# A change to a kernel

A Trainium2 kernel in Tile. Each change is traced through the code before it is run; then its result is given, and at the end why.

## The inputs

From the reference program:

~~~python
D_MODEL = 1024
BATCH = 1
SEQ = 256
DEPTH = 1
PLE_DIM = 256
EPS = 1e-6
GLA_HEADS = 4
GLA_DK = 64
GLA_DV = 128
GLA_LOWRANK = 16
GLA_TAU = 16.0
GLA_CHUNK = 64
DIFF_HEADS = 4
DIFF_DH = 64
DIFF_DV = 2 * DIFF_DH
ROPE_THETA = 500000.0
ROPE_DIM = DIFF_DH // 4
Q_BLOCK = 128
N_GROUPS = 4
EXPERTS_PER_GROUP = 8
N_EXPERTS = N_GROUPS * EXPERTS_PER_GROUP
TOP_K = 2
D_EXPERT = 256
SPLIT_SIZES = (
    GLA_HEADS * GLA_DK,
    GLA_HEADS * GLA_DK,
    GLA_HEADS * GLA_DV,
    GLA_HEADS * GLA_DV,
    GLA_LOWRANK,
    DIFF_HEADS * 2 * DIFF_DH,
    DIFF_HEADS * 2 * DIFF_DH,
    DIFF_HEADS * DIFF_DV,
    D_MODEL,
    D_MODEL,
)
D_IN = sum(SPLIT_SIZES)
kernel_name = "hybrid_gla_diffattn_hmoe_block"
~~~

The reference program's inputs, by name, type and shape:

~~~text
x: float32 [1, 256, 1024]
p: float32 [1, 1, 256, 256]
positions: int32 [1, 256]
attn_norm: float32 [1, 1024]
w_in: float32 [1, 1024, 5136]
w_a2: float32 [1, 16, 256]
b_a: float32 [1, 256]
gla_norm: float32 [1, 128]
lambda_q1: float32 [1, 64]
lambda_k1: float32 [1, 64]
lambda_q2: float32 [1, 64]
lambda_k2: float32 [1, 64]
diff_subln: float32 [1, 128]
w_branch_a: float32 [1, 512, 1024]
w_branch_b: float32 [1, 512, 1024]
w_out: float32 [1, 1024, 1024]
ffn_norm: float32 [1, 1024]
w_router_group: float32 [1, 1024, 4]
b_router_group: float32 [1, 4]
w_router_expert: float32 [1, 1024, 32]
b_router_expert: float32 [1, 32]
w_gate: float32 [1, 32, 1024, 256]
w_up: float32 [1, 32, 1024, 256]
w_down: float32 [1, 32, 256, 1024]
w_ple: float32 [1, 256, 1024]
ple_norm: float32 [1, 1024]
w_ple_gate: float32 [1, 1024, 1024]
final_norm: float32 [1024]
~~~

## The kernel

This version passes the check below. Parts that the changes do not touch are left out, as marked.

~~~python
from contextlib import ExitStack
import numpy as np
import concourse.bass as bass
import concourse.tile as tile
from concourse import mybir
from concourse.masks import make_identity
from concourse._compat import with_exitstack
F32 = mybir.dt.float32
F32R = mybir.dt.float32r
BF16 = mybir.dt.bfloat16
I32 = mybir.dt.int32
U32 = mybir.dt.uint32
AF = mybir.ActivationFunctionType
ALU = mybir.AluOpType
AX = mybir.AxisListType
PSUM = bass.MemoryType.PSUM
P = 128
T = 256
NT = T // P
D = 1024
KC = D // P
EPS = 1e-6
LAMBDA_INIT = 0.2
NEG = -3.0e38
NE = 32
CAP = 32
NQ = NE // 4
FE = 256
NSLOT = 22
NFREE = NSLOT - 11
ROWS = 4
EVERY = 3
W1, W2 = 4, 3
SG = 54
LG0, LG1, LG2 = 1, 1, 1
LATE = 2
WARM = 1, 2, 2, 2
LAG = 7
DUM1, DUM2, DUM3 = 2, 3, 0
C_GQK, C_GV, C_GR, C_AL = 0, 512, 1024, 1536
C_DQ, C_DK, C_DV, C_GA, C_GB = 1552, 2064, 2576, 3088, 4112
class Ordered:
    def __init__(self, tc, engine):
        self.tc, self.engine, self.on = tc, engine, True
    def __getattr__(self, name):
        def call(*args, **kwargs):
            ins = getattr(self.engine, name)(*args, **kwargs)
            return self.tc.keep_in_program_order(ins) if self.on else ins
        return call
@with_exitstack
def kernel_body(
    ctx, tc, x, p, positions, attn_norm, w_in, w_a2, b_a, gla_norm,
    lambda_q1, lambda_k1, lambda_q2, lambda_k2, diff_subln,
    w_branch_a, w_branch_b, w_out, ffn_norm, w_router_group, b_router_group,
    w_router_expert, b_router_expert, w_gate, w_up, w_down, w_ple, ple_norm,
    w_ple_gate, final_norm, out,
):
    nc = tc.nc
    w_in, w_a2, w_branch_a, w_branch_b, w_out = w_in[0], w_a2[0], w_branch_a[0], w_branch_b[0], w_out[0]
    w_gate, w_up, w_down, w_ple, w_ple_gate = w_gate[0], w_up[0], w_down[0], w_ple[0], w_ple_gate[0]
    xs, outs = x[0], out[0]
    cst = ctx.enter_context(tc.tile_pool(name="cst", bufs=1))
    slots = ctx.enter_context(tc.tile_pool(name="slots", bufs=1))
    psa = ctx.enter_context(tc.tile_pool(name="psa", bufs=4, space=PSUM))
    psb = ctx.enter_context(tc.tile_pool(name="psb", bufs=4, space=PSUM))
    stage, ext = ExitStack(), []
    wst = stage.enter_context(tc.tile_pool(name="wst", bufs=3))
    def slot(k, shape, dtype, name):
        return (ext[0] if k == NSLOT else slots).tile([P] + shape, dtype, tag=f"S{k}", name=name)
    def acc_bank(name):
        return psa.tile([P, 512], F32, tag="pa", name=name)
    def bank(name):
        return psb.tile([P, 512], F32, tag="pb", name=name)
    V, A, E, Y, Q = (Ordered(tc, e) for e in (nc.vector, nc.scalar, nc.tensor, nc.sync, nc.gpsimd))
    def col(t, a):
        return a[:, t:t + 1]
    xh = cst.tile([P, NT, D], F32, name="xh")
    tmp = slot(9, [2048], F32, "tmp")
    early = slot(6, [2048], F32, "early")
    xsq, g_attn, invf = early[:, 0:D], early[:, 1024:1032], early[:, 1032:1040]
    ang, rnd, tmpa = [early[:, 1080 + 16 * i:1096 + 16 * i].rearrange("p (t j) -> p t j", t=NT) for i in range(3)]
    posT, lsum = early[:, 1072:1074], early[:, 1074:1076]
    av, vecs = tmp[0:KC, 1664:1792], tmp[0:10, 1536:1664]
    posi, posf = tmp[0:NT, 1280:1408].bitcast(I32), tmp[0:NT, 1408:1536]
    wa2, alT = tmp[:, 1024:1280], tmp[:, 1792:2048]
    babc = tmp[:, 0:256]
    lams = tmp[:, 256:512].rearrange("p (i n) -> p i n", i=4)
    rts = tmp[:, 512:1024].rearrange("p (i h n) -> p i h n", i=4, h=16)
    def load_x(t, n):
        Y.dma_start(xh[:, t, n * 512:(n + 1) * 512], xs[t * P:(t + 1) * P, n * 512:(n + 1) * 512])
    load_x(0, 0)
    Y.dma_start(av, attn_norm[0].rearrange("(k p) -> k p", p=P))
    load_x(1, 0)
    Q.dma_start(posi, positions[0].rearrange("(t p) -> t p", p=P))
    wr = cst.tile([P, KC, 40], F32, name="wr")
    brt = cst.tile([P, 40], F32, name="brt")
    warm = cst.tile([P, 1], F32, name="warm")
    V.memset(warm, 0.0)
    A.activation(warm, warm, AF.Sin)
# ... lines 100 to 103 left out
    ident = cst.tile([P, P], F32, name="ident")
    make_identity(nc, ident)
    halfpi = cst.tile([P, 1], F32, name="halfpi")
    Q.memset(halfpi, float(np.float32(np.pi / 2)))
    for j in range(8):
        Q.memset(invf[:, j:j + 1], float(np.float32(500000.0 ** (-j / 8.0))))
    msk = slot(10, [4, P], F32, "msk")
    tri, tru, gmask = msk[:, 0, :], msk[:, 1, :], msk[:, 2:4, :]
    Q.memset(tri, 1.0 / 16.0)
    Q.affine_select(tri, tri, pattern=[[1, P]], compare_op=ALU.is_ge, fill=0.0, base=0, channel_multiplier=-1)
    Q.memset(tri[0:64, 64:128], 0.0)
    Q.memset(tru, 1.0 / 16.0)
    Q.affine_select(tru, tru, pattern=[[-1, P]], compare_op=ALU.is_gt, fill=0.0, base=0, channel_multiplier=1)
    Q.memset(tru[64:128, 0:64], 0.0)
    ind = cst.tile([P, 2], F32, name="ind")
# ... lines 119 to 122 left out
    Q.affine_select(gmask, gmask, pattern=[[0, 2], [1, P]], compare_op=ALU.is_ge, fill=0.0, base=0, channel_multiplier=-1)
    Q.memset(gmask[0:64, :, 64:128], 0.0)
    cmask = cst.tile([P, P], F32, name="cmask")
    Q.memset(cmask, 0.0)
    Q.affine_select(cmask, cmask, pattern=[[-1, P]], compare_op=ALU.is_ge, fill=NEG, base=0, channel_multiplier=1)
# ... lines 128 to 130 left out
    iota = cst.tile([P, NE], F32, name="iota")
    Q.iota(iota, pattern=[[1, NE]], base=0, channel_multiplier=0, allow_small_or_imprecise_dtypes=True)
    def rsqrt_steps(y, ss, scale):
        n = y.shape[-1]
        v = cst.tile([P, 8], F32, tag="rs_v", name="rs_v", bufs=2)[:, 0:n]
        a = cst.tile([P, 8], F32, tag="rs_a", name="rs_a", bufs=2)[:, 0:n]
        V.tensor_scalar(v, ss, scale, EPS, ALU.mult, ALU.add)
        yi = y.bitcast(I32)
        V.tensor_scalar(yi, v.bitcast(I32), 1, None, ALU.logical_shift_right)
        V.tensor_scalar(yi, yi, -1.0, float(0x5F3759DF), ALU.mult, ALU.add)
        V.tensor_scalar(v, v, -0.5, None, ALU.mult)
        for _ in range(3):
            yield 1
            if n == 1:
                V.scalar_tensor_tensor(a, y, v, y, ALU.mult, ALU.mult)
            else:
                V.tensor_tensor(a, y, y, ALU.mult)
                V.tensor_tensor(a, a, v, ALU.mult)
            V.scalar_tensor_tensor(y, a, 1.5, y, ALU.add, ALU.mult)
    def rsqrt(ss, n, scale, name):
        y = cst.tile([P, n], F32, tag=f"rs_{name}", name=f"{name}_y")
        for _ in rsqrt_steps(y, ss, scale):
            pass
        return y
    ring = list(range(11, NSLOT)) + [2, 5, 3, 6, 8, 7, 4, 9, 10, 1, 0, NSLOT]
    ring2 = ring[:15] + ring[19:-1]
    tiles = []
    for q in range(NQ):
        tiles += [("gu", q, i) for i in range(8)] + [("d", q, j) for j in range(4) if q < NQ - LATE]
# ... lines 160 to 162 left out
    order = iter(range(len(tiles)))
    def slot_of(i):
        return ring[i] if i < len(ring) else ring2[(i - len(ring)) % len(ring2)]
    halves = []
# ... lines 167 to 191 left out
    def split(hi, lo, src, gain):
        if gain is None:
            return (A.activation(hi, src, AF.Copy),
                    V.tensor_tensor(lo, src, hi.bitcast(F32), ALU.subtract))
        return (A.activation(hi, src, AF.Copy, scale=gain),
                V.scalar_tensor_tensor(lo, src, gain, hi.bitcast(F32), ALU.mult, ALU.subtract))
    xT = [slot(i, [KC, T], F32R, f"xT{i}") for i in range(2)]
    sinT = cst.tile([P, NT, 8], F32, name="sinT")
    cosT = cst.tile([P, NT, 8], F32, name="cosT")
    def wait(n):
        for _ in range(n):
            yield 1
    def small_loads():
        yield from wait(6)
        for dst, src in ((g_exp.rearrange("p (h r) -> p h r", r=ROWS), ffn_norm[0].rearrange("(h p r) -> p h r", p=P, r=ROWS)), (babc, b_a.to_broadcast([P, 256])), (vecs[0:8, :], ffn_norm[0].rearrange("(k p) -> k p", p=P)), (vecs[8:9, :], gla_norm), (vecs[9:10, :], diff_subln),
                         *((lams[:, j, :], l.to_broadcast([P, 64])) for j, l in enumerate((lambda_q1, lambda_k1, lambda_q2, lambda_k2)))):
            yield 1
            Y.dma_start(dst, src)
    def rope_steps():
# ... lines 211 to 213 left out
        pp = bank("pp")
        E.transpose(pp[:, 0:2], posf, ident[0:NT, 0:NT])
        V.tensor_copy(posT, pp[:, 0:2])
        for t in range(NT):
            Q.tensor_scalar(ang[:, t, :], invf, posT[:, t:t + 1], None, ALU.mult)
        MAGIC = 12582912.0
        Q.tensor_scalar(rnd, ang, float(np.float32(1.0 / (2 * np.pi))), MAGIC, ALU.mult, ALU.add)
        Q.tensor_scalar(rnd, rnd, MAGIC, None, ALU.subtract)
        c1 = 201.0 / 32.0
        c2 = 253.0 / 131072.0
        c3 = float(np.float32(2 * np.pi - c1 - c2))
        for c in (c1, c2, c3):
            Q.tensor_scalar(tmpa, rnd, -c, None, ALU.mult)
            Q.tensor_tensor(ang, ang, tmpa, ALU.add)
        Q.tensor_scalar(ang, ang, 3.1415925, -3.1415925, ALU.min, ALU.max)
        yield from wait(W2)
        A.activation(sinT, ang, AF.Sin)
        A.activation(ang, ang, AF.Abs)
        A.activation(cosT, ang, AF.Sin, scale=-1.0, bias=halfpi)
        yield 1
    pv = bank("pv")
    E.transpose(pv[:, 0:8], av, ident[0:8, 0:8])
    V.tensor_copy(g_attn, pv[:, 0:8])
    xps = {}
    def x_transposed(q):
        for t in range(NT):
            xps[q, t] = bank(f"pxT{t}{q}")
            for j in range(4):
                E.transpose(xps[q, t][:, j * P:(j + 1) * P], xh[:, t, (4 * q + j) * P:(4 * q + j + 1) * P], ident)
    def x_parts(k, ts=range(NT)):
        q, j = k // 4, k % 4
        if (q, 0) not in xps:
            x_transposed(q)
        for t in ts:
            split(xT[0][:, k, t * P:(t + 1) * P], xT[1][:, k, t * P:(t + 1) * P], xps[q, t][:, j * P:(j + 1) * P], g_attn[:, k:k + 1])
    scr = cst.tile([P, P], BF16, name="scr")
    ssx = cst.tile([P, NT], F32, name="ssx")
    rstd = []
    ready = []
    def until(what):
        while what not in ready:
            yield 1
    def x_norm():
        yield from wait(4)
        for t in range(NT):
            yield 1
            A.activation(xsq, xh[:, t, :], AF.Square, accum_out=ssx[:, t:t + 1])
        rstd.append(cst.tile([P, NT], F32, name="rstd"))
        yield 1
        yield from rsqrt_steps(rstd[0], ssx, 1.0 / D)
        yield 1
        A.activation(gqk[0], gqk_acc[0], AF.Copy, scale=col(0, rstd[0]))
        V.tensor_scalar(gqk[1], gqk_acc[1], col(1, rstd[0]), None, ALU.mult)
        ready.append("rstd")
    units, raws, parts, fill = [], {}, {}, list(range(NFREE))
    back, side = lanes = [[], []]
    def raw_load(i):
        if i < len(units) and i not in raws and i not in parts and i >= state["i"]:
            src, kc, n, name = units[i][0]
            raws[i] = wst.tile([P, kc, n], F32, tag="w_raw", name=f"{name}_r", bufs=4)
            Y.dma_start(raws[i], src.rearrange("(k p) n -> p k n", p=P))
    def part(i):
        if i < len(units) and i not in parts:
            src, kc, n, name = units[i][0]
            if i == 0:
                x_parts(0, [0])
            elif i < KC:
                x_parts(i)
            if units[i][3]:
                parts[i] = [wst.tile([P, kc, n], F32R, tag=f"w_{c}", name=f"{name}_{c}") for c in "hl"]
# ... lines 284 to 288 left out
    def step(n=1, lane=0):
        for _ in range(n):
            gens = lanes[lane]
            while gens:
                try:
                    waits[lane] = next(gens[0]) or 2
                    break
                except StopIteration:
                    gens.pop(0)
    def both(*gens):
        gens = list(gens)
        while gens:
            for g in list(gens):
                try:
                    next(g)
                except StopIteration:
                    gens.remove(g)
            yield 1
    def run(upto):
        while state["i"] < upto:
            i = state["i"]
            for a in range(5):
                raw_load(i + a)
                if a < 3:
                    part(i + a)
            units[i][1](parts.pop(i))
            state["i"] = i + 1
            part(i + 3)
            raw_load(i + 5)
            if units[i][2]:
                units[i][2]()
            for lane in range(2):
                waits[lane] -= 1
                if waits[lane] <= 0:
                    waits[lane] = 2
                    step(lane=lane)
            if i >= KC and i % EVERY == EVERY - 1:
                if fill and not halves:
                    fill.pop()
                    refill(whole=False)
                if halves:
                    Y.dma_start(*halves.pop(0))
    state = {"i": 0}
    waits = [2, 2]
    def mm3(acc, a, b, first, last):
        E.matmul(acc, a[0], b[0], start=first, stop=False)
        E.matmul(acc, a[1], b[0], start=False, stop=False)
        E.matmul(acc, a[0], b[1], start=False, stop=last)
    def stream(aT, nk, w, c0, name, done, mk=acc_bank):
        acc = []
        def emit(k):
            def f(ws):
                if k == 0:
                    acc.extend(mk(f"{name}_{t}") for t in range(NT))
                for t in range(NT):
                    mm3(acc[t], [a[:, k, t * P:(t + 1) * P] for a in aT], [w_[:, 0, :] for w_ in ws], k == 0, k == nk - 1)
            return f
        for k in range(nk):
            units.append(((w[k * P:(k + 1) * P, c0:c0 + 512], 1, 512, f"{name}_{k}"), emit(k),
                          (lambda: done(acc)) if k == nk - 1 else None, True))
    def proj(c0, dst, name, then=None):
        def done(acc):
            for t in range(NT):
                A.activation(dst[t], acc[t], AF.Copy, scale=col(t, rstd[0]))
            if then is not None:
                back.append(then())
        stream(xT, KC, w_in, c0, name, done)
    gq = slot(2, [4, 512], F32, "gq")
    gqk, gv = [gq[:, t, :] for t in range(NT)], [gq[:, 2 + t, :] for t in range(NT)]
    glc = slot(5, [2048], F32, "glc")
    xl = glc[:, 0:512].rearrange("p (t n) -> p t n", t=NT)
    la = glc[:, 512:1024].rearrange("p (t n) -> p t n", t=NT)
    eb = glc[:, 1024:1792].rearrange("p (i n) -> p i n", i=3)
    ke = glc[:, 1792:2048]
    gqk_acc = []
    stream(xT, KC, w_in, C_GQK, "gqk", gqk_acc.extend)
    for i in range(2):
        raw_load(i)
    for t in range(NT):
        load_x(t, 1)
    gains = cst.tile([P, 10], F32, name="gains")
    g_ffn, g_gla = gains[:, 0:8], gains[:, 8:9]
    g_exp = cst.tile([P, KC], F32, name="g_exp")
    g_diff = cst.tile([P, 1], F32, name="g_diff")
    nlam = cst.tile([P, 1], F32, name="nlam")
    def small_steps():
        pv = bank("pv2")
        E.transpose(pv[:, 0:10], vecs, ident[0:10, 0:10])
        V.tensor_copy(gains, pv[:, 0:10])
        V.tensor_scalar(g_diff, gains[:, 9:10], 1.0 - LAMBDA_INIT, None, ALU.mult)
        V.tensor_tensor(lams[:, 0::2, :], lams[:, 0::2, :], lams[:, 1::2, :], ALU.mult)
        V.tensor_reduce(lsum, lams[:, 0::2, :], AX.X, ALU.add)
        yield 1
        A.activation(lsum, lsum, AF.Exp)
        V.tensor_tensor(nlam, lsum[:, 1:2], lsum[:, 0:1], ALU.subtract)
        V.tensor_scalar(nlam, nlam, LAMBDA_INIT, None, ALU.subtract)
        yield 1
# ... lines 386 to 388 left out
    def forget(k0):
        def f(ws):
            if k0 == 0:
                pal.append(bank("pal"))
            for c in range(2):
                for k in range(4):
                    E.matmul(pal[0][32 * k:32 * k + 32, 0:T], ws[:, k, 0:32], xT[c][:, k0 + k, :].bitcast(F32),
                             start=k0 == c == 0, stop=k0 > 0 and c == 1)
            if k0:
                V.tensor_copy(alT, pal[0][:, 0:T])
        return f
    def log_gate():
        yield from until("rstd")
        for t in range(NT):
            pl = bank(f"pl{t}")
            E.matmul(pl[:, 0:256], alT[:, t * P:(t + 1) * P], wa2, start=True, stop=True)
            V.scalar_tensor_tensor(xl[:, t, :], pl[:, 0:256], col(t, rstd[0]), babc, ALU.mult, ALU.add)
        V.scalar_tensor_tensor(la, xl, -1.0, xl, ALU.mult, ALU.max)
        A.add_instruction(mybir.InstLoadActFuncSet(name=nc.get_next_instruction_name(), act_func_set_id=6))
        yield LG0
        A.activation(la, la, AF.Exp, scale=-1.0)
        yield LG1
        A.activation(la, la, AF.Ln, bias=1.0)
# ... lines 412 to 423 left out
    decT = cst.tile([P, 2, 2 * NT], F32, name="decT")
# ... lines 425 to 428 left out
    ssa = cst.tile([P, NT, 4], F32, name="ssa")
# ... lines 430 to 483 left out
            def intra(h, c=None):
                r = slice(0, P) if c is None else slice(64 * c, 64 * c + 64)
                E.matmul(po[r, h * P:(h + 1) * P], attT[t][:, h, r], gv[t][:, h * P:(h + 1) * P], start=h == 0,
                                 stop=h == 3 and c not in cs)
# ... lines 488 to 505 left out
    ssb = cst.tile([P, NT, 4], F32, name="ssb")
# ... lines 507 to 520 left out
    def diff_steps():
# ... lines 522 to 533 left out
        mx = cst.tile([P, NT, 8], F32, name="mx")
        sm = cst.tile([P, NT, 8], F32, name="sm")
# ... lines 536 to 556 left out
        def exps(t):
            for hc in range(8):
                A.activation(ss[t][:, hc, :], ss[t][:, hc, :], AF.Exp, scale=0.125, bias=mx[:, t, hc:hc + 1], accum_out=sm[:, t, hc:hc + 1])
                if hc % 2:
                    yield 1
        def weights(t):
            s = ss[t]
            V.reciprocal(sm[:, t], sm[:, t])
            V.tensor_scalar(sm[:, t, 4:8], sm[:, t, 4:8], nlam, None, ALU.mult)
            for h in range(4):
                V.tensor_scalar(s[:, 4 + h, :], s[:, 4 + h, :], sm[:, t, 4 + h:5 + h], None, ALU.mult)
                V.scalar_tensor_tensor(s[:, h, :], s[:, h, :], sm[:, t, h:h + 1], s[:, 4 + h, :], ALU.mult, ALU.add)
                yield 1
# ... lines 570 to 602 left out
    def gate_r(acc):
        for t in range(NT):
            A.activation(sr[t], acc[t], AF.Copy, scale=col(t, rstd[0]))
        back.append(head_steps(1))
    def gate_r_steps():
        sgr.append(slot(7, [NT, 512], F32, "sgr"))
        for t in range(NT):
            yield 1
            A.activation(sgr[0][:, t, :], sr[t], AF.Sigmoid)
    def gate_ab(b, n):
        def done(acc):
            if b == n == 0:
                side.append(gate_r_steps())
                side.append(head_steps(0))
            for t in range(NT):
                A.activation(sg[t][:, b, n * 512:(n + 1) * 512], acc[t], AF.Sigmoid, scale=col(t, rstd[0]))
        return done
    oTs, sgr = {}, []
    def head_steps(b):
        o, ss = ((oa, ssa), (ob, ssb))[b]
        r = cst.tile([P, 4 * NT], F32, name=f"ro{b}")
        yield from rsqrt_steps(r, ss.rearrange("p t h -> p (t h)"), 1.0 / P)
        for t in range(NT):
            (Q, V)[b].tensor_tensor(o[t], o[t], r[:, 4 * t:4 * t + 4].unsqueeze(2).to_broadcast([P, 4, P]), ALU.mult)
            if b == 0:
                Q.tensor_tensor(o[t], o[t], sr[t].rearrange("p (h v) -> p h v", h=4), ALU.mult)
                Q.tensor_tensor(o[t], o[t], sgr[0][:, t, :].rearrange("p (h v) -> p h v", h=4), ALU.mult)
            yield 1
        if b == 0:
            yield 5
        oT = slot((7, 4)[b], [2, 4, T], F32R, f"oT{b}")
        oTs[b] = oT
        for t in range(NT):
            pt = bank(f"poT{t}{b}")
            for h in range(4):
                E.transpose(pt[:, h * P:(h + 1) * P], o[t][:, h, :], ident)
            sl = [oT[:, i, :, t * P:(t + 1) * P] for i in range(2)]
            split(sl[0], sl[1], pt.rearrange("p (h t) -> p h t", h=4), (g_gla, g_diff)[b])
            yield 2 - b
    stream(xT, KC, w_in, C_GR, "gr", gate_r)
    for n in range(2):
        for b in range(2):
            stream(xT, KC, w_in, (C_GA, C_GB)[b] + n * 512, f"sg{b}{n}", gate_ab(b, n))
    run(SG)
    A.activation(warm, warm, AF.Sigmoid)
    run(len(units) - 12)
    Q.memset(wr[:, :, 4:8], 0.0)
    Q.memset(brt[:, 4:8], NEG)
    Y.dma_start(wr[:, :, 0:4], w_router_group[0].rearrange("(k p) g -> p k g", p=P))
    Y.dma_start(wr[:, :, 8:40], w_router_expert[0].rearrange("(k p) g -> p k g", p=P))
    Q.tensor_tensor(wr, wr, g_ffn.unsqueeze(2).to_broadcast([P, KC, 40]), ALU.mult)
    Y.dma_start(brt[:, 0:4], b_router_group.to_broadcast([P, 4]))
    Y.dma_start(brt[:, 8:40], b_router_expert.to_broadcast([P, NE]))
    run(len(units) - 4)
    for lane in (1, 0):
        while lanes[lane]:
            step(lane=lane)
    fill.extend(range(2))
    mT = []
    def branch(b, n):
        def done(acc):
            for t in range(NT):
                sl = sg[t][:, b, n * 512:(n + 1) * 512]
                V.tensor_tensor(sl, acc[t], sl, ALU.mult)
            if b == 1:
                back.append(merge_steps(n))
        return done
    def merge_steps(n):
        if n == 0:
            mT.extend(slot(i, [KC, T], F32R, f"mT{i}") for i in range(2))
        for t in range(NT):
            sl = sg[t][:, 0, n * 512:(n + 1) * 512]
            V.tensor_tensor(sl, sl, sg[t][:, 1, n * 512:(n + 1) * 512], ALU.add)
        yield 3
        for t in range(NT):
            pt = bank(f"pmT{t}{n}")
            for j in range(4):
                k = 4 * n + j
                E.transpose(pt[:, j * P:(j + 1) * P], sg[t][:, 0, k * P:(k + 1) * P], ident)
            sl = [mT[i][:, 4 * n:4 * n + 4, t * P:(t + 1) * P] for i in range(2)]
            split(sl[0], sl[1], pt.rearrange("p (k t) -> p k t", k=4), None)
            yield
        if n == 1:
            fill.extend(range(2))
    for n in range(2):
        for b, w in enumerate((w_branch_a, w_branch_b)):
            stream([oTs[b][:, i] for i in range(2)], 4, w, n * 512, f"y{b}{n}", branch(b, n), (acc_bank, bank)[n * b])
    accw = []
    def out_unit(k, n):
        def f(ws):
            if k == 0 and n == 0:
                accw.extend([acc_bank(f"wo{m}_{t}") for m in range(2)] for t in range(NT))
            if k == KC - 1 and n == 0:
                accw.append(ws)
                return
            ms = [(n, ws)] if k < KC - 1 else [(0, accw.pop()), (1, ws)]
            for t in range(NT):
                for m, w in ms:
                    mm3(accw[t][m], [a[:, k, t * P:(t + 1) * P] for a in mT], [w_[:, 0, :] for w_ in w], k == 0, k == KC - 1)
        return f
    for k in range(KC):
        for n in range(2):
            units.append(((w_out[k * P:(k + 1) * P, n * 512:(n + 1) * 512], 1, 512, f"wo{n}_{k}"), out_unit(k, n),
                          (lambda: fill.extend(range(2))) if (k, n) == (1, 1) else None, True))
    run(len(units))
    while back:
        step()
    ss2 = cst.tile([P, NT, 2], F32, name="ss2")
    ph1 = {}
    def h1_half(t, n):
        sl = xh[:, t, n * 512:(n + 1) * 512]
        V.tensor_tensor(sl, accw[t][n], sl, ALU.add)
        ph1[t, n] = bank(f"ph1T{t}{n}")
        for j in range(4):
            k = 4 * n + j
            E.transpose(ph1[t, n][:, j * P:(j + 1) * P], xh[:, t, k * P:(k + 1) * P], ident)
    def h1_square(t, n):
        A.activation(accw[t][n], xh[:, t, n * 512:(n + 1) * 512], AF.Square, scale=1.0 / 32, accum_out=ss2[:, t, n:n + 1])
    for t in range(NT):
        for n in range(2):
            h1_half(t, n)
# ... lines 724 to 726 left out
    ext.append(ctx.enter_context(tc.tile_pool(name="ext", bufs=1)))
    refill(3 + len(fill))
    del fill[:]
    Y.on = False
    wk = ctx.enter_context(tc.tile_pool(name="wk", bufs=1))
    misc = wk.tile([P, D], F32, name="misc")
    hTb, pwb, hsb = misc[:, 0:512].rearrange("p (a s) -> p a s", a=4), misc[:, 512:768], misc[:, 768:1024]
    wrf = wr.rearrange("p k n -> p (k n)")
    late_s = []
    def xg_tile(name):
        return wk.tile([P, KC, P], F32, tag="xg", name=name)
    def ys_tile(q):
        if q < 2:
            return wk.tile([P, D], F32, tag="xg", name=f"ys{q}")
        if not late_s:
            late_s.append(slot(NSLOT, [4, 512], F32, "late"))
        return late_s[0][:, 0:2, :].rearrange("p a b -> p (a b)")
    onesb = wk.tile([P, P], BF16, name="onesb")
    Q.memset(onesb, 1.0)
    trib = scr
    Q.affine_select(trib, onesb, pattern=[[1, P]], compare_op=ALU.is_ge, fill=0.0, base=0, channel_multiplier=-1)
    def transposed(dst, t, name):
        for q in range(2):
            pt = bank(f"{name}{t}{q}")
            for j in range(4):
                k = 4 * q + j
                E.transpose(pt[:, j * P:(j + 1) * P], xh[:, t, k * P:(k + 1) * P], ident)
            V.tensor_tensor(dst[:, 4 * q:4 * q + 4, :], pt.rearrange("p (k t) -> p k t", k=4),
                                    g_ffn[:, 4 * q:4 * q + 4].unsqueeze(2).to_broadcast([P, 4, P]), ALU.mult)
    lg = wk.tile([P, NT, 40], F32, name="lg")
    Mb = wk.tile([P, NT, NE], BF16, name="Mb")
    comb = wrf[:, 0:64].rearrange("p (t e) -> p t e", t=NT)
    rk = wk.tile([P, NT, NE], F32, name="rk")
    h1T = [xg_tile("h1T0"), misc.rearrange("p (k s) -> p k s", k=KC)]
    prs = [acc_bank(f"pr{t}") for t in range(NT)]
    rstd2 = wk.tile([P, NT], F32, name="rstd2")
    mhalf = wk.tile([P, 1], F32, name="mhalf")
    Q.memset(mhalf, -0.5)
    def inv_root(y, ms):
        V.scalar_tensor_tensor(y, ms[0], EPS, ms[1], ALU.add, ALU.add)
        Q.tensor_tensor(y, y, mhalf, ALU.pow)
    for t in range(NT):
# ... lines 769 to 774 left out
        inv_root(col(t, rstd2), (ss2[:, t, 0:1], ss2[:, t, 1:2]))
        for k in range(KC):
            E.matmul(prs[t][:, 0:40], h1T[t][:, k, :], wr[:, k, :], start=k == 0, stop=k == KC - 1)
    def sm(shape, name, dt=F32):
        return wk.tile([P] + shape, dt, name=f"r_{name}")
# ... lines 780 to 782 left out
    pk = bank("pk")
    dfs, pqs, pgs = {}, {}, {}
    def one_hot(q, t):
        if q not in dfs:
            dfs[q] = wk.tile([P, NT, 4, CAP], BF16, tag="df", name=f"df{q}")
            pqs[q] = wk.tile([P, NT, 4 * CAP], F32, tag="pq", name=f"pq{q}")
        df = dfs[q][:, t]
        yield V.tensor_tensor(df, rk[:, t, 4 * q:4 * q + 4].unsqueeze(2).to_broadcast([P, 4, CAP]),
                              iota[:, 0:CAP].unsqueeze(1).to_broadcast([P, 4, CAP]), ALU.subtract)
        yield V.tensor_scalar(pqs[q][:, t, :], df.rearrange("p e s -> p (e s)"), 1.0, col(t, rstd2), ALU.is_equal, ALU.mult)
    def gather(q, t):
        if q not in pgs:
            pgs[q] = [bank(f"pxg{q}{kk}") for kk in range(2)]
        for kk in range(2):
            for j in range(4):
                E.matmul(pgs[q][kk][:, j * P:(j + 1) * P], xh[:, t, kk * 512 + j:(kk + 1) * 512:ROWS], pqs[q][:, t, :],
                         start=t == 0 and j == 0, stop=t == NT - 1 and j == 3)
                yield 1
    def route(t):
        yield V.scalar_tensor_tensor(lg[:, t, :], prs[t][:, 0:40], col(t, rstd2), brt, ALU.mult, ALU.add)
        yield V.max(g8[:, t, :], lg[:, t, 0:8])
        yield V.max_index(gi8[:, t, :], g8[:, t, :], lg[:, t, 0:8])
        yield V.tensor_tensor(pen[:, t, :], iota[:, 0:4], gi8[:, t, 0:1].to_broadcast([P, 4]), ALU.not_equal)
        yield V.scalar_tensor_tensor(em[:, t, :].rearrange("p (g j) -> p g j", g=4), pen[:, t, :].unsqueeze(2).to_broadcast([P, 4, 8]),
                                     NEG, lg[:, t, 8:40].rearrange("p (g j) -> p g j", g=4), ALU.mult, ALU.add)
        yield V.max(e8[:, t, :], em[:, t, :])
        yield V.max_index(ei8[:, t, :], e8[:, t, :], em[:, t, :])
        yield V.tensor_tensor(oh[:, t], iota.unsqueeze(1).to_broadcast([P, 2, NE]), ei8[:, t, 0:2].unsqueeze(2).to_broadcast([P, 2, NE]),
                              ALU.is_equal)
        yield V.tensor_tensor(Mb[:, t, :], oh[:, t, 0, :], oh[:, t, 1, :], ALU.add)
        sl = pk[:, t * NE:(t + 1) * NE]
        for u in range(t):
            E.matmul(sl, onesb, Mb[:, u, :], start=u == 0, stop=False)
        E.matmul(sl, trib, Mb[:, t, :], start=t == 0, stop=True)
        ready.append(f"pk{t}")
        keep_warm((DUM2, DUM3)[t])
        yield V.tensor_tensor(rk[:, t, :], sl, Mb[:, t, :], ALU.mult)
        yield from one_hot(0, t)
        for i, _ in enumerate(gather(0, t)):
            if i:
                yield from until("pk1")
    def keep_warm(n):
        idle = bank("idle") if n else None
        for _ in range(n):
            E.matmul(idle[:, 0:P], ident, ident, start=True, stop=True)
    keep_warm(DUM1)
    routes = [route(t) for t in range(NT)]
# ... lines 830 to 835 left out
    def late():
# ... lines 837 to 840 left out
        for t in range(NT):
            A.activation(gex, lg[:, t, 0:8], AF.Exp, bias=ngm[:, t, :], accum_out=gp[:, t:t + 1])
            A.activation(pe[:, t, :], e8[:, t, 0:2], AF.Exp, bias=nem[:, t, :], accum_out=pw[:, t:t + 1])
        V.tensor_tensor(pw, pw, gp, ALU.mult)
        V.reciprocal(pw, pw)
        V.tensor_tensor(pe, pe, pw.unsqueeze(2).to_broadcast([P, NT, 2]), ALU.mult)
        V.tensor_tensor(oh, oh, pe.unsqueeze(3).to_broadcast([P, NT, 2, NE]), ALU.mult)
        V.tensor_tensor(comb, oh[:, :, 0, :], oh[:, :, 1, :], ALU.add)
    def counts():
        pc = bank("pc")
        for t in range(NT):
            E.matmul(pc[:, 0:NE], onesb, Mb[:, t, :], start=t == 0, stop=t == NT - 1)
        cmax = wk.tile([P, 1], F32, name="cmax")
        over = wk.tile([P, 1], I32, name="over")
        V.tensor_reduce(cmax, pc[:, 0:NE], AX.X, ALU.max)
        V.tensor_scalar(over, cmax, CAP + 0.5, None, ALU.is_gt)
        return over
    def overflow():
        flag = nc.values_load(counts()[0:1, 0:1], min_val=0, max_val=1)
        with tc.If(flag > 0):
# ... lines 861 to 863 left out
            for t in range(NT):
                transposed(hx[t], t, "ov_x")
            pb4 = [bank(f"ov_p{i}") for i in range(4)]
            wt2 = late_s[0][:, 0, :]
            hT, hh = hTb.rearrange("p (f t) s -> p f (t s)", f=2), hsb
            with tc.For_i(0, NE, 1) as e:
                for k in range(KC):
                    for c, w in enumerate((w_gate, w_up)):
                        Q.dma_start(wt2[:, c * FE:(c + 1) * FE],
                                          w[bass.ds(e, 1), k * P:(k + 1) * P, :].rearrange("e p f -> p (e f)"))
                    for t in range(NT):
                        E.matmul(pb4[t], hx[t][:, k, :], wt2, start=k == 0, stop=k == KC - 1)
                for t in range(NT):
                    A.activation(hh, pb4[t][:, 0:FE], AF.Silu, scale=col(t, rstd2))
                    V.scalar_tensor_tensor(hh, pb4[t][:, FE:], col(t, rstd2), hh, ALU.mult, ALU.mult)
                    V.tensor_scalar(hh, hh, cw[:, t, bass.ds(e, 1)], None, ALU.mult)
                    pt = pb4[2 + t]
                    for f in range(2):
                        E.transpose(pt[:, f * P:(f + 1) * P], hh[:, f * P:(f + 1) * P], ident)
                    V.tensor_copy(hT[:, :, t * P:(t + 1) * P], pt[:, 0:256].rearrange("p (f t) -> p f t", f=2))
                for n in range(2):
                    for f in range(2):
                        Q.dma_start(wt2, w_down[bass.ds(e, 1), f * P:(f + 1) * P, n * 512:(n + 1) * 512]
                                          .rearrange("e p f -> p (e f)"))
                        for t in range(NT):
                            E.matmul(yp[t][n], hT[:, f, t * P:(t + 1) * P], wt2, start=False, stop=False)
    kept = []
    def ple_steps():
        pin_s, rows = slot(ring[15], [4, 512], F32, "pin"), slot(ring[16], [2, D], F32, "rows")
        pin = pin_s[:, 0, :].rearrange("p (t n) -> p t n", t=NT)
        pT = pin_s[:, 1, :].rearrange("p (k t) -> p k t", k=2)
        wpl, ple = slot(ring[17], [2, D], F32, "wpl"), slot(ring[18], [NT, D], F32, "ple")
        Y.dma_start(pin, p[0, 0].rearrange("(t p) n -> p t n", p=P))
        norms = [pin_s[32 * i:32 * i + 1, 2:4, :] for i in range(2)]
        Y.dma_start(norms[0].rearrange("p a b -> p (a b)"), ple_norm)
        Y.dma_start(norms[1].rearrange("p a b -> p (a b)"), final_norm.unsqueeze(0))
        Y.dma_start(wpl, w_ple.rearrange("(k p) n -> p k n", p=P))
        one = cmask[0:64, :]
        Q.memset(one, 1.0)
        yield
        pt = bank("ppT")
        for t in range(NT):
            for k in range(2):
                E.transpose(pt[:, k * T + t * P:k * T + (t + 1) * P], pin[:, t, k * P:(k + 1) * P], ident)
        V.tensor_copy(pT.rearrange("p k t -> p (k t)"), pt)
        yield
        for i in range(2):
# ... lines 911 to 915 left out
        sse = wk.tile([P, NT, 2], F32, name="sse")
# ... lines 917 to 929 left out
    yp = []
# ... lines 931 to 941 left out
        for kk in range(0, KC, 4):
# ... lines 943 to 954 left out
            wts = [wtiles.pop(("gu", q, 4 * h + j)) for j in range(4)]
# ... lines 956 to 964 left out
        hs = hsb
# ... lines 966 to 968 left out
        pt = bank(f"phT{q}")
# ... lines 970 to 996 left out
    for q in range(NQ - LATE):
        experts_in(q)
        hT = hTs[q]
        py = [bank(f"py{q}{n}") for n in range(2)]
# ... lines 1001 to 1011 left out
        if q == 0:
            yp.extend([acc_bank(f"y{t}{n}") for n in range(2)] for t in range(NT))
        for t in range(NT):
            for n in range(2):
                E.matmul(yp[t][n], hT[:, 2 + t, :], ys[:, n * 512:(n + 1) * 512], start=q == 0, stop=q == NQ - LATE - 1)
        if q == 2:
            overflow()
# ... lines 1019 to 1021 left out
    while back:
        step()
    rows, ple = kept
    one1 = wk.tile([P, 1], F32, name="one1")
    Q.memset(one1, 1.0)
    last_h, last_o = misc[:, 0:512], slot(NSLOT, [2 * LATE, P], F32R, "oT_last")
    for c in range(LATE):
        q = NQ - LATE + c
        hTs[q] = last_h[:, c * 256:(c + 1) * 256].rearrange("p (a s) -> p a s", a=2)
        oTs_[q] = last_o[:, 2 * c:2 * c + 2, :]
        wsl[q] = wk.tile([P, 1], F32, name=f"wsl{q}")
    for q in range(NQ - LATE, NQ):
        experts_in(q)
    for t in range(NT):
        for n in range(2):
            sl = xh[:, t, n * 512:(n + 1) * 512]
            V.tensor_tensor(sl, yp[t][n], sl, ALU.add)
    V.on = A.on = E.on = Q.on = True
    h2T = [slot((ring[15], ring[17])[c], [KC, T], F32R, f"h2T{c}") for c in range(2)]
    first = tiles.index(("gu", NQ - 1, 6))
    ysb = wk.tile([P, 2, 2, 256], F32R, tag="xg", name="ys_last")
    pg, wgs = {}, {}
    def outs_of(c, i):
        return [ysb[:, (LATE * i + c) % 2, j, :] for j in range(2)]
    def down(c, i):
        q = NQ - LATE + c
        wt, py = wtiles.pop(("dq", q, i)), bank(f"pyq{c}{i}")
        for f in range(2):
            for e in range(4):
                E.matmul(py[32 * e:32 * e + 32, 0:256], hTs[q][:, f, 32 * e:32 * e + 32], wt[:, 2 * e + f, :],
                         start=f == 0, stop=f == 1)
        split(*outs_of(c, i), py[:, 0:256], None)
    def scatter(c, i):
        if c == 0:
            pzs[i] = bank(f"pz{i}")
        for t in range(NT):
            for j, y in enumerate(outs_of(c, i)):
                E.matmul(pzs[i][:, t * 256:(t + 1) * 256], oTs_[NQ - LATE + c][:, t, :], y,
                         start=c == t == j == 0, stop=c == LATE - 1 and t == j == 1)
        if c == LATE - 1:
            sl = xh[:, :, i * 256:(i + 1) * 256]
            V.tensor_tensor(sl, pzs[i].rearrange("p (t n) -> p t n", t=NT), sl, ALU.add)
    def wg_parts(i):
        raw = wtiles.pop(("wg", 0, i))
        wgs[i] = [slot(slot_of(first + 2 * i + c), [2, D], F32R, f"wg{i}{c}") for c in range(2)]
        for k in range(2):
            A.activation(wgs[i][0][:, k, :], raw[:, k, :], AF.Copy)
        return [lambda k=k: V.tensor_tensor(wgs[i][1][:, k, :], raw[:, k, :], wgs[i][0][:, k, :].bitcast(F32), ALU.subtract)
                for k in range(2)]
    def turn(i):
        pt = bank(f"ph2T{i}")
        for j in range(2):
            for t in range(NT):
                E.transpose(pt[:, j * T + t * P:j * T + (t + 1) * P], xh[:, t, (2 * i + j) * P:(2 * i + j + 1) * P], ident)
        los = wg_parts(i)
        los[0]()
        split(*[h[:, 2 * i:2 * i + 2, :].rearrange("p k t -> p (k t)") for h in h2T], pt, None)
        los[1]()
    def gate(i, k, c, t, n):
        if (t, n) not in pg:
            pg[t, n] = acc_bank(f"pg{t}{n}")
        E.matmul(pg[t, n], h2T[c == 1][:, 2 * i + k, t * P:(t + 1) * P], wgs[i][c == 2][:, k, n * 512:(n + 1) * 512],
                 start=i == k == c == 0, stop=i == 3 and k == 1 and c == 2)
    pzs = {}
# ... lines 1086 to 1090 left out
    for i in range(3):
# ... lines 1092 to 1094 left out
        for count, then in order:
            for _ in range(count):
                gate(*g.pop(0))
            if then:
                then()
    sgs = slot(slot_of(first + 9), [NT, D], F32, "sgs")
    sso = [[wk.tile([P, 1], F32, name=f"sso{t}{j}") for j in range(2 + t)] for t in range(NT)]
    ro = [wk.tile([P, 1], F32, name=f"ro_{t}") for t in range(NT)]
    pieces = [(0, 0, 512, 0), (0, 512, 1024, 1), (1, 0, 512, 0), (1, 512, 768, 1), (1, 768, 1024, 2)]
    def sig(p_):
        t, a, b, j = p_
        A.activation(sgs[:, t, a:b], pg[t, a // 512][:, a % 512:a % 512 + b - a], AF.Sigmoid)
    def mul(p_, engine=V):
        t, a, b, j = p_
        engine.tensor_tensor(sgs[:, t, a:b], sgs[:, t, a:b], ple[:, t, a:b], ALU.mult)
    def add(p_):
        t, a, b, j = p_
        V.tensor_tensor(xh[:, t, a:b], xh[:, t, a:b], sgs[:, t, a:b], ALU.add)
    def square(p_):
        t, a, b, j = p_
        A.activation(pg[t, a // 512][:, a % 512:a % 512 + b - a], xh[:, t, a:b], AF.Square, scale=1.0 / 32, accum_out=sso[t][j])
    def square_v(p_):
        t, a, b, j = p_
        V.scalar_tensor_tensor(pg[0, 0][:, 0:b - a], xh[:, t, a:b], 1.0 / D, xh[:, t, a:b], ALU.mult, ALU.mult,
                               accum_out=sso[t][j])
    def normed(t, n, engine=Q):
        cs = slice(n * 512, (n + 1) * 512)
        engine.tensor_tensor(sgs[:, t, cs], xh[:, t, cs], rows[:, 1, cs], ALU.mult)
    def scaled(t, a, b):
        sl = sgs[:, t, a:b]
        A.activation(sl, sl, AF.Copy, scale=ro[t])
        Y.dma_start(outs[t * P:(t + 1) * P, a:b], sl)
    def finished(t, a, b):
        sl = xh[:, t, a:b]
        V.scalar_tensor_tensor(sl, sl, ro[t], rows[:, 1, a:b], ALU.mult, ALU.mult)
        Y.dma_start(outs[t * P:(t + 1) * P, a:b], sl)
    def root(t):
        if t:
            V.tensor_tensor(sso[t][0], sso[t][0], sso[t][1], ALU.add)
        inv_root(ro[t], (sso[t][0], sso[t][-1]))
    for banks in (((0, 0), (0, 1)), ((1, 0),), ((1, 1),)):
        for c in range(3):
            for t, n in banks:
                for k in range(2):
                    gate(3, k, c, t, n)
    b00, b01, b10, h0, h1 = pieces
    for f, *a in ((sig, b00), (mul, b00), (sig, b01), (mul, b01, Q), (add, b00), (sig, b10), (square, b00), (mul, b10), (normed, 0, 0),
                  (add, b01), (sig, h0), (sig, h1), (square, b01), (add, b10), (mul, h0), (root, 0), (mul, h1), (normed, 0, 1),
                  (add, h0), (square, b10), (add, h1), (scaled, 0, 0, 512), (square, h0), (square_v, h1), (root, 1), (normed, 1, 0, V),
                  (scaled, 0, 512, 1024), (scaled, 1, 0, 512), (finished, 1, 512, 768), (finished, 1, 768, 1024)):
        f(*a)
_INS = ['x', 'p', 'positions', 'attn_norm', 'w_in', 'w_a2', 'b_a', 'gla_norm', 'lambda_q1', 'lambda_k1',
        'lambda_q2', 'lambda_k2', 'diff_subln', 'w_branch_a', 'w_branch_b', 'w_out', 'ffn_norm',
        'w_router_group', 'b_router_group', 'w_router_expert', 'b_router_expert', 'w_gate', 'w_up', 'w_down',
        'w_ple', 'ple_norm', 'w_ple_gate', 'final_norm']
_OUTS = [((1, 256, 1024), 'float32')]
def kernel(**inputs):
# ... lines 1152 to 1158 left out
    for name in _INS:
        a = _np.ascontiguousarray(inputs[name])
        arrays[f"in_{name}_dram"] = a
        args.append(nc.dram_tensor(f"in_{name}_dram", a.shape, _mybir.dt.from_np(a.dtype), kind="ExternalInput").ap())
    for i, (shape, dtype) in enumerate(_OUTS):
        dt = _mybir.dt.from_np(_np.dtype(dtype))
        args.append(nc.dram_tensor(f"out_{i}_dram", shape, dt, kind="ExternalOutput").ap())
# ... lines 1166 to 1171 left out
~~~

## The check

Each version is built for the chip and then run in the instruction-level simulator with its race detector on. The run must end, and the outputs must be finite and agree with the reference within bounds. A version can fail by a data race, a semaphore race, a deadlock, NaN or inf, wrong values, a read of memory that it has not written, or a refusal by the build. The simulator fills memory that was never written with NaN and refuses most reads of bytes that still belong to an earlier tile. Tile gives a tile its slot at its first write; tiles of one tag take their slots in the order in which the code first writes them, while other ready work may be reordered; a deadlock over slots is found when the kernel is built.

## Change 1, to the kernel above

~~~diff
--- before.py
+++ after.py
@@ -67,6 +67,10 @@
     wst = stage.enter_context(tc.tile_pool(name="wst", bufs=3))
     def slot(k, shape, dtype, name):
         return (ext[0] if k == NSLOT else slots).tile([P] + shape, dtype, tag=f"S{k}", name=name)
+    def by_rows(a):
+        return a.rearrange("q (p r) -> q p r", r=ROWS)
+    def by_runs(a):
+        return a.rearrange("q (r p) -> q p r", r=ROWS)
     def acc_bank(name):
         return psa.tile([P, 512], F32, tag="pa", name=name)
     def bank(name):
@@ -75,6 +79,7 @@
     def col(t, a):
         return a[:, t:t + 1]
     xh = cst.tile([P, NT, D], F32, name="xh")
+    xn = slot(NSLOT - 1, [NT, D], F32, "xn")
     tmp = slot(9, [2048], F32, "tmp")
     early = slot(6, [2048], F32, "early")
     xsq, g_attn, invf = early[:, 0:D], early[:, 1024:1032], early[:, 1032:1040]
@@ -87,7 +92,7 @@
     lams = tmp[:, 256:512].rearrange("p (i n) -> p i n", i=4)
     rts = tmp[:, 512:1024].rearrange("p (i h n) -> p i h n", i=4, h=16)
     def load_x(t, n):
-        Y.dma_start(xh[:, t, n * 512:(n + 1) * 512], xs[t * P:(t + 1) * P, n * 512:(n + 1) * 512])
+        Y.dma_start(xn[:, t, n * 512:(n + 1) * 512], xs[t * P:(t + 1) * P, n * 512:(n + 1) * 512])
     load_x(0, 0)
     Y.dma_start(av, attn_norm[0].rearrange("(k p) -> k p", p=P))
     load_x(1, 0)
@@ -239,7 +244,7 @@
         for t in range(NT):
             xps[q, t] = bank(f"pxT{t}{q}")
             for j in range(4):
-                E.transpose(xps[q, t][:, j * P:(j + 1) * P], xh[:, t, (4 * q + j) * P:(4 * q + j + 1) * P], ident)
+                E.transpose(xps[q, t][:, j * P:(j + 1) * P], xn[:, t, (4 * q + j) * P:(4 * q + j + 1) * P], ident)
     def x_parts(k, ts=range(NT)):
         q, j = k // 4, k % 4
         if (q, 0) not in xps:
@@ -257,7 +262,7 @@
         yield from wait(4)
         for t in range(NT):
             yield 1
-            A.activation(xsq, xh[:, t, :], AF.Square, accum_out=ssx[:, t:t + 1])
+            A.activation(xsq, xn[:, t, :], AF.Square, accum_out=ssx[:, t:t + 1])
         rstd.append(cst.tile([P, NT], F32, name="rstd"))
         yield 1
         yield from rsqrt_steps(rstd[0], ssx, 1.0 / D)
@@ -366,6 +371,10 @@
         raw_load(i)
     for t in range(NT):
         load_x(t, 1)
+    for n in range(2):
+        for t in range(NT):
+            cs = slice(n * 512, (n + 1) * 512)
+            Q.tensor_copy(by_runs(xh[:, t, cs]), by_rows(xn[:, t, cs]))
     gains = cst.tile([P, 10], F32, name="gains")
     g_ffn, g_gla = gains[:, 0:8], gains[:, 8:9]
     g_exp = cst.tile([P, KC], F32, name="g_exp")
@@ -648,9 +657,11 @@
     run(len(units) - 12)
     Q.memset(wr[:, :, 4:8], 0.0)
     Q.memset(brt[:, 4:8], NEG)
-    Y.dma_start(wr[:, :, 0:4], w_router_group[0].rearrange("(k p) g -> p k g", p=P))
-    Y.dma_start(wr[:, :, 8:40], w_router_expert[0].rearrange("(k p) g -> p k g", p=P))
-    Q.tensor_tensor(wr, wr, g_ffn.unsqueeze(2).to_broadcast([P, KC, 40]), ALU.mult)
+    for h in range(2):
+        hs = slice(h * 512, (h + 1) * 512)
+        Y.dma_start(wr[:, 4 * h:4 * h + 4, 0:4], w_router_group[0][hs, :].rearrange("(p r) g -> p r g", r=ROWS))
+        Y.dma_start(wr[:, 4 * h:4 * h + 4, 8:40], w_router_expert[0][hs, :].rearrange("(p r) g -> p r g", r=ROWS))
+    Q.tensor_tensor(wr, wr, g_exp.unsqueeze(2).to_broadcast([P, KC, 40]), ALU.mult)
     Y.dma_start(brt[:, 0:4], b_router_group.to_broadcast([P, 4]))
     Y.dma_start(brt[:, 8:40], b_router_expert.to_broadcast([P, NE]))
     run(len(units) - 4)
@@ -710,8 +721,8 @@
     ss2 = cst.tile([P, NT, 2], F32, name="ss2")
     ph1 = {}
     def h1_half(t, n):
-        sl = xh[:, t, n * 512:(n + 1) * 512]
-        V.tensor_tensor(sl, accw[t][n], sl, ALU.add)
+        sl = by_runs(xh[:, t, n * 512:(n + 1) * 512])
+        V.tensor_tensor(sl, by_rows(accw[t][n]), sl, ALU.add)
         ph1[t, n] = bank(f"ph1T{t}{n}")
         for j in range(4):
             k = 4 * n + j
@@ -752,7 +763,7 @@
                 k = 4 * q + j
                 E.transpose(pt[:, j * P:(j + 1) * P], xh[:, t, k * P:(k + 1) * P], ident)
             V.tensor_tensor(dst[:, 4 * q:4 * q + 4, :], pt.rearrange("p (k t) -> p k t", k=4),
-                                    g_ffn[:, 4 * q:4 * q + 4].unsqueeze(2).to_broadcast([P, 4, P]), ALU.mult)
+                                    g_exp[:, 4 * q:4 * q + 4].unsqueeze(2).to_broadcast([P, 4, P]), ALU.mult)
     lg = wk.tile([P, NT, 40], F32, name="lg")
     Mb = wk.tile([P, NT, NE], BF16, name="Mb")
     comb = wrf[:, 0:64].rearrange("p (t e) -> p t e", t=NT)
@@ -795,7 +806,8 @@
             pgs[q] = [bank(f"pxg{q}{kk}") for kk in range(2)]
         for kk in range(2):
             for j in range(4):
-                E.matmul(pgs[q][kk][:, j * P:(j + 1) * P], xh[:, t, kk * 512 + j:(kk + 1) * 512:ROWS], pqs[q][:, t, :],
+                k = 4 * kk + j
+                E.matmul(pgs[q][kk][:, j * P:(j + 1) * P], xh[:, t, k * P:(k + 1) * P], pqs[q][:, t, :],
                          start=t == 0 and j == 0, stop=t == NT - 1 and j == 3)
                 yield 1
     def route(t):
@@ -870,7 +882,7 @@
                 for k in range(KC):
                     for c, w in enumerate((w_gate, w_up)):
                         Q.dma_start(wt2[:, c * FE:(c + 1) * FE],
-                                          w[bass.ds(e, 1), k * P:(k + 1) * P, :].rearrange("e p f -> p (e f)"))
+                                          w[bass.ds(e, 1), k // 4 * 512 + k % 4:(k // 4 + 1) * 512:ROWS, :].rearrange("e p f -> p (e f)"))
                     for t in range(NT):
                         E.matmul(pb4[t], hx[t][:, k, :], wt2, start=k == 0, stop=k == KC - 1)
                 for t in range(NT):
@@ -1032,13 +1044,14 @@
         wsl[q] = wk.tile([P, 1], F32, name=f"wsl{q}")
     for q in range(NQ - LATE, NQ):
         experts_in(q)
+    first = tiles.index(("gu", NQ - 1, 6))
+    hn = slot(slot_of(first - 6), [NT, D], F32, "hn")
     for t in range(NT):
         for n in range(2):
-            sl = xh[:, t, n * 512:(n + 1) * 512]
-            V.tensor_tensor(sl, yp[t][n], sl, ALU.add)
+            cs = slice(n * 512, (n + 1) * 512)
+            V.tensor_tensor(by_rows(hn[:, t, cs]), by_rows(yp[t][n]), by_runs(xh[:, t, cs]), ALU.add)
     V.on = A.on = E.on = Q.on = True
     h2T = [slot((ring[15], ring[17])[c], [KC, T], F32R, f"h2T{c}") for c in range(2)]
-    first = tiles.index(("gu", NQ - 1, 6))
     ysb = wk.tile([P, 2, 2, 256], F32R, tag="xg", name="ys_last")
     pg, wgs = {}, {}
     def outs_of(c, i):
@@ -1059,7 +1072,7 @@
                 E.matmul(pzs[i][:, t * 256:(t + 1) * 256], oTs_[NQ - LATE + c][:, t, :], y,
                          start=c == t == j == 0, stop=c == LATE - 1 and t == j == 1)
         if c == LATE - 1:
-            sl = xh[:, :, i * 256:(i + 1) * 256]
+            sl = hn[:, :, i * 256:(i + 1) * 256]
             V.tensor_tensor(sl, pzs[i].rearrange("p (t n) -> p t n", t=NT), sl, ALU.add)
     def wg_parts(i):
         raw = wtiles.pop(("wg", 0, i))
@@ -1072,7 +1085,7 @@
         pt = bank(f"ph2T{i}")
         for j in range(2):
             for t in range(NT):
-                E.transpose(pt[:, j * T + t * P:j * T + (t + 1) * P], xh[:, t, (2 * i + j) * P:(2 * i + j + 1) * P], ident)
+                E.transpose(pt[:, j * T + t * P:j * T + (t + 1) * P], hn[:, t, (2 * i + j) * P:(2 * i + j + 1) * P], ident)
         los = wg_parts(i)
         los[0]()
         split(*[h[:, 2 * i:2 * i + 2, :].rearrange("p k t -> p (k t)") for h in h2T], pt, None)
@@ -1109,23 +1122,23 @@
         engine.tensor_tensor(sgs[:, t, a:b], sgs[:, t, a:b], ple[:, t, a:b], ALU.mult)
     def add(p_):
         t, a, b, j = p_
-        V.tensor_tensor(xh[:, t, a:b], xh[:, t, a:b], sgs[:, t, a:b], ALU.add)
+        V.tensor_tensor(hn[:, t, a:b], hn[:, t, a:b], sgs[:, t, a:b], ALU.add)
     def square(p_):
         t, a, b, j = p_
-        A.activation(pg[t, a // 512][:, a % 512:a % 512 + b - a], xh[:, t, a:b], AF.Square, scale=1.0 / 32, accum_out=sso[t][j])
+        A.activation(pg[t, a // 512][:, a % 512:a % 512 + b - a], hn[:, t, a:b], AF.Square, scale=1.0 / 32, accum_out=sso[t][j])
     def square_v(p_):
         t, a, b, j = p_
-        V.scalar_tensor_tensor(pg[0, 0][:, 0:b - a], xh[:, t, a:b], 1.0 / D, xh[:, t, a:b], ALU.mult, ALU.mult,
+        V.scalar_tensor_tensor(pg[0, 0][:, 0:b - a], hn[:, t, a:b], 1.0 / D, hn[:, t, a:b], ALU.mult, ALU.mult,
                                accum_out=sso[t][j])
     def normed(t, n, engine=Q):
         cs = slice(n * 512, (n + 1) * 512)
-        engine.tensor_tensor(sgs[:, t, cs], xh[:, t, cs], rows[:, 1, cs], ALU.mult)
+        engine.tensor_tensor(sgs[:, t, cs], hn[:, t, cs], rows[:, 1, cs], ALU.mult)
     def scaled(t, a, b):
         sl = sgs[:, t, a:b]
         A.activation(sl, sl, AF.Copy, scale=ro[t])
         Y.dma_start(outs[t * P:(t + 1) * P, a:b], sl)
     def finished(t, a, b):
-        sl = xh[:, t, a:b]
+        sl = hn[:, t, a:b]
         V.scalar_tensor_tensor(sl, sl, ro[t], rows[:, 1, a:b], ALU.mult, ALU.mult)
         Y.dma_start(outs[t * P:(t + 1) * P, a:b], sl)
     def root(t):
~~~

### Trace

1. The hunks in order.
 - `by_rows` and `by_runs`: two views of a `[q, 512]` row as `[q, 128, 4]`, one with steps 4 and 1, the other with steps 1 and 128.
 - `xn = slot(NSLOT - 1, [NT, D], F32, "xn")`: a tile of tag S21, 8 KiB per partition.
 - `load_x`, `x_transposed` and `x_norm`: `xn` in place of `xh`.
 - Four `Q.tensor_copy` calls fill `xh`, permuted, from `xn`.
 - Router weights: loaded by `(p r)` rows and scaled by `g_exp`.
 - `h1_half`: permuted add from PSUM.
 - `transposed`: uses `g_exp`.
 - `gather`: contiguous 128-column chunks.
 - `overflow`: weight rows with step 4.
 - `first` is moved up; `hn = slot(slot_of(first - 6), ...)` is new; `yp` is added to `xh` into `hn`.
 - The tail reads and writes `hn` in place of `xh`.

2. The permutation. The copy gives `xh[r*128+p] = xn[4p+r]` inside each half of 512. For p=0, r=0 that is column 0 from 0; for p=1, r=2 it is column 257 from 6; for p=127, r=3 it is column 511 from 511. The old gather read `kk*512 + j` with step 4, so partition p of chunk j held feature 512kk+4p+j. The new chunk `k = 4*kk + j` holds the same feature. `g_exp` is loaded as `"(h p r) -> p h r"`, so `g_exp[p, 4h+r]` is the gain of 512h+4p+r. The new `wr` rows match it, and the overflow rows `k // 4 * 512 + k % 4` with step 4 match too: k=0 gives 0, 4, ..., 508 and k=7 gives 515, ..., 1023, 128 rows each. The values agree.

3. Is `g_exp` written before the `wr` multiply? It is the first entry of the list in `small_loads`, ahead of `vecs`, from which the old `g_ffn` was made. Where the generators are queued is left out, but a point that had `gains` comes after the `g_exp` load.

4. Operand rules. The Q copies run SBUF to SBUF, so GpSimd touches no PSUM. `by_rows(accw[t][n])` and `by_rows(yp[t][n])` are VectorE reads of PSUM with one PSUM input each; the other input is SBUF. The Trainium skill's PSUM page allows VectorE at most one PSUM tensor input, and fp32 addresses are aligned. The strides stay within a row of one partition. All are legal.

5. `xn` on S21. `ring` begins with 11 to 21, so S21 is `ring[10]`, one of the `NFREE` = 11 slots filled late by `fill.pop()` during `run`, one at a time from unit 11 on. The first writer of S21 is now `load_x`, and a weight load into S21 then waits for the readers of `xn`: the transposes of units 0 to 7, the squares and the four copies. Those copies wait only for `load_x` DMAs issued earlier on Y. Nothing among them waits for a later weight tile, so no cycle is seen there. The tag already exists, so no space is added.

6. Are h1 and the sums of squares still right? `h1_half` adds `accw` (natural) to `xh` (permuted) through matching views. `h1_square` sums over a half, so order does not matter. The final `yp` is in natural columns and `hn` is written through `by_rows`, with `xh` read through `by_runs`. Every column of `hn` is written before the transposes and adds of the tail. The values close here.

7. `cs`, `hs` and `h` become names of the body. `hs = hsb` and the `cs` of `normed` are local to functions. `cs` in `intra` belongs to gla_steps, whose lines are partly left out.

8. Which slot does `hn` take? `tiles` per q: 8 gu, plus 4 d for q < 2. So q=0 is 0–11, q=1 is 12–23, q=2 is 24–31, q=3 is 32–39, if the left-out lines 160–162 only append. Then `first` = 38 and `first - 6` = 32, tile `("gu", 3, 0)`. `ring` has 23 entries and `ring2` has 15 + 3 = 18. `slot_of(32)` is `ring2[9]` = S20. Tile 32 is read in `experts_in(3)`, ahead of `hn`, so that occupant is not the trouble.

9. Does a later weight tile share S20? The code pops `("dq", q, i)` for two q and four i, 8 tiles, and `("wg", 0, i)` for four i, 4 tiles. Appended, they are 40–51. The next users of a `ring2` slot are 18 further on: tile 50 has (50-23)%18 = 9, also S20. Tile 51 takes S21. Tiles 34–39 have no successor, so `first - 4` upward is free, while `first - 6` and `first - 5` are reused. The old tail slots, `first` to `first + 7` and `first + 9`, are all on the free side.

10. What follows for the tag S20, with bufs=1? Tile 50 is a late one: with the wg tiles last it is `("wg", 0, 2)`; interleaved by i it would be a last dq tile. If its load comes first in the code, when tile 32's slot is freed in `experts_in(3)`, then the first write of `hn` must wait until tile 50 is read for the last time. Its readers, `wg_parts(2)` or a late `down`, come after `turn(0)`, whose `E.transpose` reads `hn`. With `V.on = A.on = E.on = Q.on = True` those queues keep program order, so the reader of tile 50 stands behind work that needs `hn`. `hn` waits for tile 50 and tile 50's release waits for `hn`.

11. What if the load of tile 50 comes after `hn` in the code? Then it waits for the release of `hn`, whose last reader is `finished` or `normed`, and these need all `gate` matmuls, hence the weights of tile 50. That is a cycle as well. Either order closes it.

12. What would undo this? Only lines 160–162 placing four or so of the dq tiles before q=3's gu tiles, which would make `first` larger and leave tile `first - 6` without a successor. The refill code is left out too. The dq tiles are consumed after both `experts_in` calls, so an append is the order of use.

13. Ranking. The permutation, gains, PSUM reads and `xn` close in steps 2 to 6. The riskiest new access is the first write of `hn` in S20, which shares its one slot with weight tile 50; the cycle does not depend on the schedule but on the left-out tile order. The forecast is a deadlock over slots, expected to be found when the kernel is built.

Verdict before the run: it deadlocks (chance of passing: 32 in 100).

### Result

The version deadlocked.

~~~text
DeadlockException: Deadlock detected!
Tile hn_3419 (needed by I-3420, InstTensorTensor from kernel.py::47) is waiting for a slot of tag 'S14' of pool 'slots' (bufs=1); all of that tag's slots are held by wt98_3380.
If the tiles on a line above must be live at the same time, raise bufs= for their tag or give some of them another tag.
  line 1179, in kernel: with _tile.TileContext(nc) as tc:
~~~

## Trying a fix

Steps 9 and 10 found it; step 8 miscounts. `NQ = NE // 4` is 8, so `first - 6` is 80, hence S14; `wt98` is likely `("dq", 7, 3)`, 18 tiles later. `hn` needs a slot whose expert tile has no successor: `first - 4`, S16; its next would be 100.

~~~diff
--- before.py
+++ after.py
@@ -1046,5 +1046,5 @@
         experts_in(q)
     first = tiles.index(("gu", NQ - 1, 6))
-    hn = slot(slot_of(first - 6), [NT, D], F32, "hn")
+    hn = slot(slot_of(first - 4), [NT, D], F32, "hn")
     for t in range(NT):
         for n in range(2):
~~~

Tile 82, `("gu", 7, 2)`, is consumed in `experts_in(7)`, before `hn`. With 88 expert tiles and twelve `dq` and `wg` tiles, the last is 99, on S15, so nothing later claims S16. The printed tail tiles use other tags, and the size is unchanged. The remaining risk is a left-out user of S16, or left-out lines that still expect natural columns or the old gain, which the deadlock would have hidden. Both look unlikely. Chance of passing: 88 in 100.

The patched version passed the check.

The run confirms that `hn` in S16 clears the deadlock, and that no second fault the check can see lay behind it; the patched version was not run on a chip. The patch cures the fault for the check and gives up no part of the change. "the last is 99" and the naming of `wt98` rest on left-out lines. By the same count `first - 3` to `first - 1` would serve too.

## Why change 1 failed

The rule is in `slot_of` and `bufs=1`: a tile kept to the end may not share its tag with a weight tile whose readers stand behind it, whichever of the two comes first in the code. Before the change the `yp` sum stayed in `xh`, in the pool `cst`, and the other tail tiles that go through `slot_of` began at `first`, past the last tile with a successor. So no such tile shared its slot with a weight tile whose readers stand behind it.

On a chip. The build stops while the instructions are being ordered, so no program exists and nothing reaches a chip.

The trace in hindsight. The forecast was right. Steps 9 and 10 decided it: a late weight tile 18 places on is loaded into the slot before `hn`.

Step 8 is false: "q=3 is 32–39" takes four groups. With `NQ` at 8, d tiles run for q < 6 and `first` is 86 rather than "38"; the tile at `first - 6` is 80 and the slot S14 rather than "S20". Step 9 carries this on: "40–51" is 88–99, "tile 50" is 98, "Tile 51 takes S21" is tile 99 in S15, and "34–39" is 82–87. The gap of 18 and `first - 4` hold.

Step 5's "from unit 11 on" is false: 8 % 3 is 2, so it is from unit 8 on.

Steps 8, 9 and 12 rested on left-out appends; the results agree with an append after the groups. Steps 10 to 13 repeat the numbers: their "S20" is S14, tile 50 is 98, `experts_in(3)` is `experts_in(7)`, and "q=3's gu tiles" are those of q=7. Step 12's "four or so" is too many: two dq tiles placed earlier would put `first - 6` at 82, whose successor, 100, does not exist. Step 11's branch did not occur.

To carry over. When a change puts a new long-lived tile into a rotating list of one-buffer slots, compute the tile's slot from the real constants and check whether a later entry of the list, one rotation on, is loaded into it while its readers stand behind the new tile.
